# A change to a kernel

A Trainium2 kernel in raw Bass for eight cores. Each change is traced through the code before it is run; then its result is given, and at the end why.

## The inputs

From the reference program:

~~~python
D_MODEL = 2048
BATCH = 1
SEQ = 8192
DEPTH = 2
DEC_BATCH = 16
DEC_SEQ = 16
PAST_LEN = 1024
CHUNK = 64
N_MIXERS = 2
N_ATTN_LAYERS = (DEPTH + 1) // 2
N_CONV_LAYERS = DEPTH // 2
HEAD_DIM = 64
N_HEADS = D_MODEL // HEAD_DIM
N_KV_HEADS = 8
GROUP = N_HEADS // N_KV_HEADS
ATTN_WIDTH = N_HEADS * HEAD_DIM
KV_WIDTH = N_KV_HEADS * HEAD_DIM
WINDOW = 128
WIN_CHUNKS = WINDOW // CHUNK
ROT_DIM = HEAD_DIM // 4
ROPE_THETA = 500000.0
CONV_WIDTH = 31
CONV_CH = D_MODEL
LN_EPS = 1e-5
DEEPNORM_ALPHA = (2.0 * DEPTH) ** 0.25
DEEPNORM_BETA = (8.0 * DEPTH) ** -0.25
def setup_inputs(seed: int = 0) -> dict:
    key = jax.random.key(seed)
    ks = jax.random.split(key, 20)
    f32 = jnp.float32
    wc = min(WINDOW, PAST_LEN)
    nrm = lambda k, shape, s: jax.random.normal(k, shape, f32) * s
    return {
        'x_prompt': nrm(ks[0], (BATCH, SEQ, D_MODEL), 1.0),
        'x_sample': nrm(ks[1], (DEC_BATCH, DEC_SEQ, D_MODEL), 1.0),
        'cache_k': nrm(ks[2], (N_ATTN_LAYERS, DEC_BATCH, wc, N_KV_HEADS, HEAD_DIM), 1.0),
        'cache_v': nrm(ks[3], (N_ATTN_LAYERS, DEC_BATCH, wc, N_KV_HEADS, HEAD_DIM), 1.0),
        'state_conv': nrm(ks[4], (N_CONV_LAYERS, DEC_BATCH, CONV_WIDTH - 1, CONV_CH), 0.5),
        'attn_w_in': nrm(ks[5], (N_ATTN_LAYERS, D_MODEL, 2 * ATTN_WIDTH + 2 * KV_WIDTH), D_MODEL ** -0.5),
        'attn_sink': nrm(ks[6], (N_ATTN_LAYERS, N_HEADS), 0.5),
        'attn_w_out': nrm(ks[7], (N_ATTN_LAYERS, ATTN_WIDTH, D_MODEL), DEEPNORM_BETA * ATTN_WIDTH ** -0.5),
        'conv_w_in': nrm(ks[8], (N_CONV_LAYERS, D_MODEL, 3 * CONV_CH), D_MODEL ** -0.5),
        'conv_w_dw': nrm(ks[9], (N_CONV_LAYERS, CONV_WIDTH, CONV_CH), CONV_WIDTH ** -0.5),
        'conv_b_dw': nrm(ks[10], (N_CONV_LAYERS, CONV_CH), 0.02),
        'conv_ln_g': 1.0 + nrm(ks[11], (N_CONV_LAYERS, CONV_CH), 0.02),
        'conv_ln_b': nrm(ks[12], (N_CONV_LAYERS, CONV_CH), 0.02),
        'conv_w_out': nrm(ks[13], (N_CONV_LAYERS, CONV_CH, D_MODEL), DEEPNORM_BETA * CONV_CH ** -0.5),
        'post_ln_g': 1.0 + nrm(ks[14], (DEPTH, D_MODEL), 0.02),
        'post_ln_b': nrm(ks[15], (DEPTH, D_MODEL), 0.02),
    }
~~~

## The kernel

This version passes the check below. Parts that the changes do not touch are left out, as marked.

~~~python
import numpy as np
import concourse.bass as bass
import concourse.mybir as mybir
from concourse.bass_utils import run_bass_kernel_spmd
from contextlib import ExitStack
F32 = mybir.dt.float32
BF = mybir.dt.bfloat16
AF = mybir.ActivationFunctionType
OP = mybir.AluOpType
NCORES = 8
ALPHA = float((2.0 * 2) ** 0.25)
EPS = 1e-5
NEG = -30000.0
NSLOT = 1280
NU = 288
NC = 280
NE = 7
GATE_BLOCKS = ((128, 512), (640, 512), (1152, 128))
RANGES = ((0, 92), (92, 92), (184, 88))
TILES_C = [(i, i * 128, 128) for i in range(1, 10)]
TILES_E = [(0, 0), (0, 1), (1, 0), (1, 1), None, (2, 0), (2, 1), (3, 0), (3, 1)]
def conv_order(ct):
    if ct == 0:
        return [(p, r) for r in range(3) for p in "abg"]
    if ct == 15:
        return [("a", 0), ("b", 0), ("a", 1), ("b", 1), ("c", 0), ("a", 2), ("c", 1), ("b", 2), ("c", 2), ("c", 3),
                ("g", 0), ("g", 1), ("g", 2)]
    return [("a", 0), ("b", 0), ("g", 0), ("a", 1), ("c", 0), ("b", 1), ("g", 1), ("c", 1), ("a", 2), ("c", 2),
            ("b", 2), ("c", 3), ("g", 2)]
def qk_schedule():
    out, pending, n, f = [], [], 0, 0
    for wb in range(5):
        for i in (range(1, 10) if wb < 4 else range(10)):
            out.append(("group", n, wb, i))
            pending.append((n, wb, i))
            n += 1
            if len(pending) == 5:
                out.append(("flush", f, [(s,) + p for s, p in enumerate(pending[:3])]))
                f += 1
                del pending[:3]
        while pending:
            out.append(("flush", f, [(s,) + p for s, p in enumerate(pending[:3])]))
            f += 1
            del pending[:3]
    return out
# ... lines 46 to 58 left out
def build_nc():
    nc = bass.Bass("TRN2", target_bir_lowering=False)
    pe, act, dve, pool, sp = nc.tensor, nc.scalar, nc.vector, nc.gpsimd, nc.sync
    def din(name, shape):
        return nc.dram_tensor(name, list(shape), F32, kind="ExternalInput").ap()
    def dout(name, shape):
        return nc.dram_tensor(name, list(shape), F32, kind="ExternalOutput").ap()
# ... lines 66 to 95 left out
    x1s = nc.dram_tensor("x1s", [1152, 2048], F32, kind="Internal").ap()
    top = {"at": 16512}
    def sb(name, shape, dt, at=None):
        size = int(np.prod(shape[1:])) * (4 if dt == F32 else 2)
        size = (size + 31) // 32 * 32
        if at is None:
            at = top["at"]
            top["at"] = at + size
        return nc.alloc_sbuf_tensor_at(name, list(shape), dt, offset=at), at + size
# ... lines 105 to 124 left out
    TOP = 229368 // 32 * 32
# ... lines 126 to 165 left out
    rstdc, p = sb("rstdc", [128, 1], F32, p)
# ... lines 167 to 170 left out
    r4, sq = [], []
# ... lines 172 to 194 left out
    Cn, pe0 = sb("Cn", [128, 16, 4, NC], BF, base)
# ... lines 196 to 217 left out
    Wk = [Wk0[:, i, :] for i in range(6)] + [Wk6[:, i, :] for i in range(3)] + [Wk9[:, i, :] for i in range(7)]
    zt = [sb("zt0", [128, 16, 128], F32, p)[0], sb("zt1", [128, 16, 128], F32, pz)[0]]
# ... lines 220 to 222 left out
    lnGe, p = sb("lnGe", [128, 2048], F32, oW)
    mr4 = []
# ... lines 225 to 229 left out
    lnBe, p = sb("lnBe", [128, 2048], F32, pe0)
    x32e = []
# ... lines 232 to 236 left out
    stte, p = sb("stte", [128, 4, 6], F32, p)
    mve, p = sb("mve", [128, 2], F32, p)
    sde, p = sb("sde", [128, 1], F32, p)
    rstde, p = sb("rstde", [128, 1], F32, p)
    assert p <= TOP - 12288
    def ps(es, name, shape, dt):
        return es.enter_context(nc.psum_tensor(name, list(shape), dt))
    with ExitStack() as es:
        psT = [ps(es, "psT%d" % i, [128, 2048], BF) for i in range(2)]
    with ExitStack() as es:
        psA = [ps(es, "psA%d" % i, [128, 512], F32) for i in range(3)]
        psQ = [ps(es, "psQ%d" % i, [128, 512], BF) for i in range(3)]
    with ExitStack() as es:
        pS = [ps(es, "pS%d" % i, [128, 1024], F32) for i in range(2)]
        pO = [ps(es, "pO%d" % i, [128, 512], F32) for i in range(2)]
        pD = [ps(es, "pD%d" % i, [128, 512], F32) for i in range(2)]
    with ExitStack() as es:
        pC = [ps(es, "pC%d" % i, [128, 512], F32) for i in range(6)]
        pT = ps(es, "pT", [128, 2048], BF)
    with ExitStack() as es:
        pa = [ps(es, "pa%d" % i, [128, 512], F32) for i in range(2)]
        pb = [ps(es, "pb%d" % i, [128, 512], F32) for i in range(2)]
        pg = [ps(es, "pg%d" % i, [128, 512], F32) for i in range(2)]
        pc = [ps(es, "pc%d" % i, [128, 512], F32) for i in range(2)]
    with ExitStack() as es:
        pst = [None] * 4
        for s in (2, 3, 0, 1):
            pst[s] = [ps(es, "pst%d_%d" % (s, i), [128, 512], F32) for i in range(2)]
    with ExitStack() as es:
        ps(es, "pst23", [128, 2048], F32)
        pU = ps(es, "pU", [64, 2048], F32)
    with ExitStack() as es:
        pE = [ps(es, "pE%d" % i, [128, 512], F32) for i in range(8)]
    def sem(name):
        return nc.alloc_semaphore(name=name)
    const_ld, lnc_ld, lne_ld, v_ld, st_ld, wp_ld = (
        sem(x) for x in ("const_ld", "lnc_ld", "lne_ld", "vc_ld", "st_ld", "wp_ld"))
    xb_ld = [sem("xb_ld%d" % i) for i in range(2)]
    wa_ld = [sem("wa_ld%d" % i) for i in range(3)]
    wo_ld = [sem("wo_ld%d" % i) for i in range(4)]
    ck_ld = [sem("ck_ld%d" % i) for i in range(2)]
    xc_ld = [sem("xc_ld%d" % i) for i in range(3)]
    xe_ld = [sem("xe_ld%d" % i) for i in range(3)]
    cw_ld = [sem("cw_ld%d" % i) for i in range(2)]
    co_ld = [sem("co_ld%d" % i) for i in range(5)]
# ... lines 282 to 291 left out
    S_pe, P_act, PV_pe, ckT_pe, ckT_dve = (sem(x) for x in ("S_pe", "P_act", "PV_pe", "ckT_pe", "ckT_dve"))
    den_dve, rcp_dve, ln_act, rcp_act, og_dve, att_pool = (
        sem(x) for x in ("den_dve", "rcp_dve", "ln_act", "rcp_act", "og_dve", "att_pool"))
    yc_pe, zc_dve, stc_dve, sdc_act, nc_dve = (sem(x) for x in ("yc_pe", "zc_dve", "stc_dve", "sdc_act", "normc_dve"))
    ye_pe, ze_dve, ste_dve, sde_act, ne_dve = (sem(x) for x in ("ye_pe", "ze_dve", "ste_dve", "sde_act", "norme_dve"))
    x1b_act, x1T_pe, x1T_act = sem("x1b_act"), sem("x1T_pe"), sem("x1T_act")
    stT_pe, stT_dve = sem("stT_pe"), sem("stT_dve")
    a_pe, b_pe, g_pe, sig_act, sg_act, u_dve, fix_pool = (
        sem(x) for x in ("a_pe", "b_pe", "g_pe", "sig_act", "sg_act", "u_dve", "fix_pool"))
    e_pool, conv_pe, c_act, s1_dve, s2_dve = (sem(x) for x in ("e_pool", "conv_pe", "c_act", "s1_dve", "s2_dve"))
    sum_pe, m2_act, var_dve, sdv_act, r_dve, mr_dve = (
        sem(x) for x in ("sum_pe", "m2_act", "var_dve", "sdv_act", "r_dve", "mr_dve"))
    zm_dve, zs_dve, zs_pool, sw_act, h_pool = (sem(x) for x in ("zm_dve", "zs_dve", "zs_pool", "sw_act", "h_pool"))
    ut_pe, ut_act = sem("ut_pe"), sem("ut_act")
    QK = qk_schedule()
    NQ = 46
    FLUSH_OF = {p[1]: e[1] for e in QK if e[0] == "flush" for p in e[2]}
    EVAC_BEFORE = {}
    done = 0
    for e in QK:
        if e[0] == "flush":
            EVAC_BEFORE[e[1]] = done
            done += len(e[2])
    N_EVAC, N_FLUSH = done, len(EVAC_BEFORE)
    GROUPS_THROUGH = [9, 18, 27, 36, 46, 56, 68, 80, 92, 104]
    ITEMS = attn_items()
    NI = len(ITEMS)
    def phases(ap, n):
        return ap[:, 0:4 * n].rearrange("p (s t) -> p s t", s=4)
    def xe_loaded(n):
        return 16 * (n // 3 + 1) + (16 if n % 3 == 1 and n >= 4 else 0)
    def sync_engine():
        for dst, src in ((ident32[:], identd), (cosT[:].rearrange("p a b -> p (a b)"), cosd),
# ... lines 325 to 328 left out
        sp.dma_start(out=nk_p[0:64, :], in_=t32[0][64:128, :]).then_inc(kv_st, 16)
        sp.wait_ge(rot_dve, 46)
        sp.dma_start(out=nk_p[64:128, :], in_=t32[1][0:64, :]).then_inc(kv_st, 16)
# ... lines 332 to 334 left out
        sp.dma_start(out=nv_p[0:64, :], in_=t32[0][64:128, :]).then_inc(kv_st, 16)
        sp.wait_ge(vtail_dve, 2)
        sp.dma_start(out=nv_p[64:128, :], in_=t32[1][0:64, :]).then_inc(kv_st, 16)
# ... lines 338 to 344 left out
        sp.wait_ge(kv_st, 128)
        sp.dma_start(out=lnGc[:], in_=plgd[0]).then_inc(lnc_ld, 16)
        sp.dma_start(out=lnBc[:], in_=plbd[0]).then_inc(lnc_ld, 16)
        def load_xc(n):
            i = TILES_C[n][0]
            sp.dma_start(out=x32c[n % 3][:], in_=xcat[i * 128:(i + 1) * 128, :]).then_inc(xc_ld[n % 3], 16)
        for n in range(3):
            load_xc(n)
        for n in range(9):
            sp.wait_ge(nc_dve, n + 1)
            sp.dma_start(out=x1s[n * 128:(n + 1) * 128, :], in_=x32c[n % 3][:]).then_inc(x1_st[n % 3], 16)
            if n + 3 < 9:
# ... lines 357 to 361 left out
        for ct in range(16):
# ... lines 363 to 369 left out
            for b in range(4):
                sp.wait_ge(c_act, 4 * ct + b + 1)
                for s in range(4):
                    sp.dma_start(out=Cn[32 * b:32 * b + 32, ct, s, :], in_=cst[b][32 * s:32 * s + 32, :]
                                 ).then_inc(c_st[b], 16)
        sp.wait_ge(g_pe, 48)
        sp.dma_start(out=lnGe[:], in_=plgd[1]).then_inc(lne_ld, 16)
        def load_xe(n):
            if TILES_E[n] is None:
                sp.dma_start(out=x32e[n % 3][0:16, :], in_=x1s[1088:1104, :]).then_inc(xe_ld[n % 3], 16)
                sp.dma_start(out=x32e[n % 3][16:32, :], in_=x1s[1120:1136, :]).then_inc(xe_ld[n % 3], 16)
            else:
                s, half = TILES_E[n]
                r0 = 64 + s + 512 * half
                sp.dma_start(out=x32e[n % 3][:], in_=x1s[r0:r0 + 509:4, :]).then_inc(xe_ld[n % 3], 16)
        def store_y(n):
            sp.wait_ge(ne_dve, n + 1)
            if TILES_E[n] is None:
                sp.dma_start(out=y_s[0], in_=x32e[n % 3][0:16, :]).then_inc(y_st[n % 3], 16)
                sp.dma_start(out=y_s[1], in_=x32e[n % 3][16:32, :]).then_inc(y_st[n % 3], 16)
            else:
                s, half = TILES_E[n]
                r0 = s + 512 * half
                sp.dma_start(out=y_p[r0:r0 + 509:4, :], in_=x32e[n % 3][:]).then_inc(y_st[n % 3], 16)
        sp.wait_ge(conv_pe, 64)
        load_xe(0)
        sp.wait_ge(sum_pe, 4)
        load_xe(1)
        sp.dma_start(out=lnBe[:], in_=plbd[1]).then_inc(lne_ld, 16)
        sp.wait_ge(ut_act, 1)
        for s in range(4):
            t0 = 1 if s < 2 else 0
# ... lines 402 to 408 left out
        for n in range(9):
            store_y(n)
            if n + 3 < 9:
                sp.wait_ge(y_st[n % 3], xe_loaded(n))
                load_xe(n + 3)
        sp.wait_ge(kv_st, 128)
        sp.wait_ge(cache_st, 96)
        sp.wait_ge(ut_st, 192)
        for i in range(3):
            sp.wait_ge(y_st[i], xe_loaded(6 + i))
    def pe_project(n, out, lhsT, rhs, done_sem):
        for kk in range(16):
            ins = pe.matmul(out, lhsT=lhsT(kk), rhs=rhs(kk), start=(kk == 0), stop=(kk == 15))
        ins.then_inc(done_sem, 1)
    def tensor_engine():
# ... lines 424 to 436 left out
        def group(g, lhsT, rhs, cols=512):
            if g >= 3:
                pe.wait_ge(proj_act, g - 2)
            for kk in range(16):
                ins = pe.matmul(psA[g % 3][:, 0:cols], lhsT=lhsT(kk), rhs=rhs(kk), start=(kk == 0), stop=(kk == 15))
            ins.then_inc(proj_pe, 1)
# ... lines 443 to 526 left out
        def x1_transposes(n):
            pe.wait_ge(x1b_act, n + 1)
            if n >= 1:
                pe.wait_ge(x1T_act, n)
            for kk in range(16):
                ins = pe.transpose(out=pT[:, kk * 128:(kk + 1) * 128], in_=x1b[:, kk * 128:(kk + 1) * 128],
                                   identity=identb[:])
            ins.then_inc(x1T_pe, 1)
        g = 0
        for n, (i, c0, m) in enumerate(TILES_C):
            for cg in range(4):
                if n == 0:
                    pe.wait_ge(wo_ld[cg], 16)
                if g >= 6:
                    pe.wait_ge(zc_dve, g - 5)
                W = Wc[cg] if cg < 3 else W4c
                for kk in range(16):
                    ins = pe.matmul(pC[g % 6][0:m, :], lhsT=B1[:, kk, c0:c0 + m], rhs=W[:, kk, :],
                                    start=(kk == 0), stop=(kk == 15))
                ins.then_inc(yc_pe, 1)
                g += 1
            if n >= 1:
                x1_transposes(n - 1)
        pp = {"a": (pa, a_pe, u_dve, 0), "b": (pb, b_pe, sig_act, 1), "g": (pg, g_pe, sg_act, 2)}
        def project(ct, part, r):
            it = 3 * ct + r
            p, made, free, col = pp[part]
            t0, n = RANGES[r]
            if it >= 2:
                pe.wait_ge(free, it - 1)
            for kk in range(16):
                ins = pe.matmul(phases(p[it % 2], n), lhsT=cw[ct % 2][:, kk, col * 128:(col + 1) * 128],
                                rhs=x1T[:, kk, :, t0:t0 + n], start=(kk == 0), stop=(kk == 15))
            ins.then_inc(made, 1)
        def depthwise(k):
            ct, b = k // 4, k % 4
            if b == 0:
                pe.wait_ge(up_ld[ct % 3], 256 * (ct // 3 + 1))
            pe.wait_ge(e_pool, k + 1)
            if k >= 2:
                pe.wait_ge(s1_dve, k - 1)
            for j in range(9):
                ins = pe.matmul(pc[k % 2][:, 0:NC], lhsT=E4[k % NE][:, 4 * (8 - j):4 * (8 - j) + 4, :],
                                rhs=Up[ct % 3][:, b, j:j + NC], start=(j == 0), stop=(j == 8))
            ins.then_inc(conv_pe, 1)
        pe.wait_ge(yc_pe, 36)
        pe.wait_ge(zc_dve, 36)
        for ct in range(16):
            pe.wait_ge(cw_ld[ct % 2], 16 * (ct // 2 + 1))
            for part, r in conv_order(ct):
# ... lines 577 to 586 left out
                if part == "c":
                    if ct == 1 and r == 0:
                        pe.wait_ge(stT_dve, 1)
                    depthwise(4 * (ct - 1) + r)
# ... lines 591 to 594 left out
        pe.wait_ge(s2_dve, 65)
        pe.wait_ge(sg_act, 48)
        for s in range(4):
            pe.matmul(pst[s][0][:, 0:NC], lhsT=pmask[:, s, :], rhs=S1[:], start=True, stop=True)
            pe.matmul(pst[s][1][:, 0:NC], lhsT=pmask[:, s, :], rhs=S2[:], start=True, stop=True).then_inc(sum_pe, 1)
        pe.wait_ge(mr_dve, 2)
        for ct in range(16):
            ins = pe.transpose(out=pU[:, ct * 128:(ct + 1) * 128], in_=utail[:, ct, :], identity=ident32[:])
        ins.then_inc(ut_pe, 1)
        pe.wait_ge(mr_dve, 4)
        for n, tile in enumerate(TILES_E):
            m = 32 if tile is None else 128
            if n == 1:
                pe.wait_ge(ut_act, 1)
            for cg in range(4):
                if n >= 2:
                    pe.wait_ge(ze_dve, 4 * (n - 2) + cg + 1)
                for kk in range(16):
                    if n == 0 and cg == 0 and kk in (0, 6, 9, 12, 14):
                        pe.wait_ge(co_ld[(0, 6, 9, 12, 14).index(kk)], 16)
                    if cg == 0 and kk % 4 == 0:
                        pe.wait_ge(h_pool, 4 * n + (kk // 4 + 1 if tile is not None else 4))
                    if tile is None:
                        h = hs[:, kk, :]
                    else:
                        s, half = tile
                        h = G4[:, kk, s, 8 + 128 * half:136 + 128 * half]
                    ins = pe.matmul(pE[4 * (n % 2) + cg][0:m, :], lhsT=h, rhs=Wk[kk][:, cg * 512:(cg + 1) * 512],
                                    start=(kk == 0), stop=(kk == 15))
                ins.then_inc(ye_pe, 1)
    def scalar_engine():
        act.wait_ge(const_ld, 160)
        act.activation(out=esk[:], in_=esk[:], func=AF.Exp).then_inc(esk_act, 1)
        for i in range(0, 10, 2):
            act.wait_ge(xT_pe, i + 1)
            act.activation(out=B1[:, :, i * 128:(i + 1) * 128], in_=psT[0][:].rearrange("p (k n) -> p k n", k=16),
                           func=AF.Copy).then_inc(xT_act, 1)
        for n in range(NQ):
            act.wait_ge(proj_pe, n + 1)
            if n >= 2:
                act.wait_ge(q16_pool, n - 1)
            act.activation(out=t32[n % 2][:], in_=psA[n % 3][:], func=AF.Copy).then_inc(proj_act, 1)
        for i in range(10):
            g = NQ + i
            act.wait_ge(proj_pe, g + 1)
            act.activation(out=V[:, i, :], in_=psA[g % 3][:], func=AF.Copy).then_inc(proj_act, 1)
        g = NQ + 10
        for gt in range(16):
            for c0, n in GATE_BLOCKS:
                act.wait_ge(proj_pe, g + 1)
                act.activation(out=SG[:, gt, c0 - 128:c0 - 128 + n], in_=psA[g % 3][:, 0:n],
                               func=AF.Silu).then_inc(proj_act, 1)
                g += 1
        def numerators(k):
            _, _, _, bcol, jj, nq, _ = ITEMS[k]
            n4 = 4 * nq
            pv = pS[k % 2][:].rearrange("p (h c) -> p h c", h=2)
            act.wait_ge(S_pe, k + 1)
            if k >= 2:
                act.wait_ge(PV_pe, k - 1)
            act.activation(out=P1[k % 2][:, 0:2 * n4].rearrange("p (h c) -> p h c", h=2), in_=pv[:, :, 0:n4],
                           func=AF.Exp, bias=kmA[:, bcol:bcol + 1], scale=0.125)
            act.activation(out=P2[k % 2][:, 0:2 * n4].rearrange("p (h c) -> p h c", h=2), in_=pv[:, :, 256:256 + n4],
                           func=AF.Exp, bias=kmB[:, bcol:bcol + 1], scale=0.125).then_inc(P_act, 1)
        act.wait_ge(q16_pool, NQ)
        act.wait_ge(kv_st, 128)
        numerators(0)
        for k in range(NI):
            if k + 1 < NI:
                numerators(k + 1)
            if k % 2 == 1:
                n4 = 4 * ITEMS[k][5]
                act.wait_ge(den_dve, k + 1)
                act.wait_ge(og_dve, k)
                act.activation(out=rD[:, 0:n4], in_=Dsb[:, 0:n4], func=AF.Ln).then_inc(ln_act, 1)
                act.wait_ge(ln_act, k // 2 + 1)
                act.activation(out=rD[:, 0:n4], in_=rD[:, 0:n4], func=AF.Exp, scale=-1.0).then_inc(rcp_act, 1)
        def x1_cast(n):
            act.wait_ge(nc_dve, n + 1)
            if n >= 1:
                act.wait_ge(x1T_pe, n)
            act.activation(out=x1b[:], in_=x32c[n % 3][:], func=AF.Copy).then_inc(x1b_act, 1)
        def x1_deviation(n):
            act.wait_ge(stc_dve, 4 * n + 2)
            act.activation(out=sdc[:], in_=mvc[:, 1:2], func=AF.Sqrt, bias=epst[:], scale=1.0).then_inc(sdc_act, 1)
        def x1_evac(n):
            pv = pT[:].rearrange("p (k t s) -> p k s t", k=16, s=4)
            act.wait_ge(x1T_pe, n + 1)
            if n == 0:
                act.activation(out=x1T[:, :, :, 0:24], in_=pv[:, :, :, 8:32], func=AF.Copy).then_inc(x1T_act, 1)
            elif n < 8:
                t0 = 24 + 32 * (n - 1)
                act.activation(out=x1T[:, :, :, t0:t0 + 32], in_=pv, func=AF.Copy).then_inc(x1T_act, 1)
            else:
                act.activation(out=x1T[:, :, :, 248:264], in_=pv[:, :, :, 0:16], func=AF.Copy)
                act.activation(out=x1T[:, :, :, 264:268], in_=pv[:, :, :, 16:20], func=AF.Copy)
                act.activation(out=x1T[:, :, :, 268:272], in_=pv[:, :, :, 24:28], func=AF.Copy).then_inc(x1T_act, 1)
        for n in range(8):
            x1_deviation(n)
# ... lines 694 to 696 left out
        def half_tanh(ct, r):
            it = 3 * ct + r
            n = 4 * RANGES[r][1]
            act.wait_ge(b_pe, it + 1)
            if it >= 2:
                act.wait_ge(u_dve, it - 1)
            act.activation(out=sig[it % 2][:, 0:n], in_=pb[it % 2][:, 0:n], func=AF.Tanh, scale=0.5).then_inc(sig_act, 1)
        def gate(ct, r):
            it = 3 * ct + r
            t0, n = RANGES[r]
            act.wait_ge(g_pe, it + 1)
            act.activation(out=G4[:, ct, :, t0:t0 + n], in_=phases(pg[it % 2], n), func=AF.Silu).then_inc(sg_act, 1)
        def depthwise_out(k):
            act.wait_ge(conv_pe, k + 1)
            if k >= 4:
                act.wait_ge(c_st[k % 4], 64 * (k // 4))
            act.activation(out=cst[k % 4][:], in_=pc[k % 2][:, 0:NC], func=AF.Identity, bias=bpoly[:, k:k + 1], scale=1.0)
            if k >= 2:
                act.wait_ge(s2_dve, k)
            act.activation(out=sq[k % 2][:], in_=pc[k % 2][:, 0:NC], func=AF.Square, bias=bpoly[:, k:k + 1],
                           scale=1.0).then_inc(c_act, 1)
        for ct in range(16):
            for part, r in conv_order(ct):
                if part == "b":
                    half_tanh(ct, r)
                elif part == "g":
                    gate(ct, r)
                    if ct == 0 and r == 0:
                        x1_cast(8)
                    if ct == 0 and r == 1:
                        x1_evac(8)
                elif part == "c":
                    depthwise_out(4 * (ct - 1) + r)
        for b in range(4):
            depthwise_out(60 + b)
        def squared_mean(s):
            act.wait_ge(sum_pe, s + 1)
            act.activation(out=m2[s][:], in_=pst[s][0][:, 0:NC], func=AF.Square, scale=1.0 / 2048).then_inc(m2_act, 1)
        def swish(n):
            for q in range(4):
                if TILES_E[n] is None:
                    if q == 0:
                        act.wait_ge(zs_dve, 8)
                elif n == 0:
                    act.wait_ge(zs_dve, q + 1)
                else:
                    act.wait_ge(zs_pool, 4 * (n - 1 - (n > 4)) + q + 1)
                w = 64 if TILES_E[n] is None else 128
                for ct in range(4 * q, 4 * q + 4):
                    ins = act.activation(out=zt[n % 2][:, ct, 0:w], in_=zt[n % 2][:, ct, 0:w], func=AF.Silu,
                                         bias=clb[:, ct:ct + 1], scale=clg[:, ct:ct + 1])
                ins.then_inc(sw_act, 1)
        def deviation(s):
            act.wait_ge(var_dve, s + 1)
            act.activation(out=m2[s][:], in_=r4[s][:], func=AF.Sqrt, bias=epst[:], scale=1.0).then_inc(sdv_act, 1)
        def y_deviation(n):
            m = 32 if TILES_E[n] is None else 128
            act.wait_ge(ste_dve, 4 * n + 2)
            act.activation(out=sde[0:m, :], in_=mve[0:m, 1:2], func=AF.Sqrt, bias=epst[0:m, :],
                           scale=1.0).then_inc(sde_act, 1)
        squared_mean(0)
        for s in range(1, 4):
            squared_mean(s)
            deviation(s - 1)
        deviation(3)
        swish(0)
        act.wait_ge(ut_pe, 1)
        act.activation(out=ut_sb[:], in_=pU[:], func=AF.Copy, scale=0.5).then_inc(ut_act, 1)
        swish(1)
        for n in range(9):
            y_deviation(n)
            if n + 2 < 9:
                swish(n + 2)
    def vector_tail(n, m, banks, zb, lnG, lnB, stt, mv, sd, rstd, made, xld, xld_at, ln_ld, z_dve, st_dve,
                    sd_act, norm_dve):
        for cg in range(4):
            dve.wait_ge(made, 4 * n + cg + 1)
            if cg == 0:
                dve.wait_ge(xld, xld_at)
                if n >= 1:
                    dve.wait_ge(norm_dve, n)
            cs = slice(cg * 512, (cg + 1) * 512)
            dve.scalar_tensor_tensor(out=zb[0:m, cs], in0=zb[0:m, cs], scalar=ALPHA, in1=banks[cg][0:m, :],
                                     op0=OP.mult, op1=OP.add).then_inc(z_dve, 1)
            dve.wait_ge(z_dve, 4 * n + cg + 1)
            ins = dve.bn_stats(out=stt[0:m, cg, :], in_=zb[0:m, cs])
        ins.then_inc(st_dve, 1)
        dve.wait_ge(st_dve, 4 * n + 1)
        dve.bn_aggr(out=mv[0:m, :], in_=stt[0:m, :, :].rearrange("p a b -> p (a b)")).then_inc(st_dve, 1)
        dve.wait_ge(st_dve, 4 * n + 2)
        if n == 0:
            dve.wait_ge(ln_ld, 32)
        dve.scalar_tensor_tensor(out=zb[0:m, :], in0=zb[0:m, :], scalar=mv[0:m, 0:1], in1=lnG[0:m, :],
                                 op0=OP.subtract, op1=OP.mult).then_inc(st_dve, 1)
        dve.wait_ge(sd_act, n + 1)
        dve.reciprocal(out=rstd[0:m, :], in_=sd[0:m, :]).then_inc(st_dve, 1)
        dve.wait_ge(st_dve, 4 * n + 4)
        dve.scalar_tensor_tensor(out=zb[0:m, :], in0=zb[0:m, :], scalar=rstd[0:m, 0:1], in1=lnB[0:m, :],
                                 op0=OP.mult, op1=OP.add).then_inc(norm_dve, 1)
    def vector_engine():
        dve.wait_ge(const_ld, 160)
        dve.tensor_copy(out=identb[:], in_=ident32[:])
        for s in range(4):
            dve.memset(pmask[:, s, :], 0.0)
            dve.tensor_scalar(out=cmask[32 * s:32 * s + 32, :], in0=ident32[32 * s:32 * s + 32, 32 * s:32 * s + 32],
                              scalar1=0.5, scalar2=None, op0=OP.mult)
        dve.memset(epst[:], EPS)
        dve.memset(onesb[:], 1.0).then_inc(const_dve, 1)
        dve.wait_ge(const_dve, 1)
# ... lines 806 to 813 left out
        for ev in QK:
            if ev[0] == "group":
                _, n, wb, i = ev
                xv = t32[n % 2][:].rearrange("p (h d) -> p h d", d=64)
                x1, x2 = xv[:, :, 0:8], xv[:, :, 8:16]
                cb = cosT[:, i, :].unsqueeze(1).broadcast_to([128, 8, 8])
                sn = sinT[:, i, :].unsqueeze(1).broadcast_to([128, 8, 8])
                dve.wait_ge(proj_act, n + 1)
# ... lines 822 to 828 left out
                dve.tensor_tensor(out=x1, in0=rv[0], in1=rv[1], op=OP.subtract)
                dve.tensor_tensor(out=x2, in0=rv[2], in1=rv[3], op=OP.add).then_inc(rot_dve, 1)
            else:
                _, f, batch = ev
# ... lines 833 to 843 left out
        for k in range(NI):
            _, _, _, _, jj, nq, qc0 = ITEMS[k]
            n4 = 4 * nq
            if k == 40:
                for b in range(2):
                    dve.wait_ge(ckT_pe, b + 1)
                    dve.tensor_copy(out=KTc[:, :, b, :],
                                    in_=pS[1][:, 0:256].bitcast(BF).rearrange("p (c n) -> p c n", c=4)).then_inc(ckT_dve, 1)
            esb = esk[:, jj * 4:(jj + 1) * 4].unsqueeze(2).broadcast_to([128, 4, nq])
            dve.wait_ge(PV_pe, k + 1)
            if k == 0:
                dve.wait_ge(esk_act, 1)
            dve.tensor_tensor(out=Dsb[:, 0:n4].rearrange("p (g q) -> p g q", g=4),
                              in0=pD[k % 2][:, 0:n4].rearrange("p (g q) -> p g q", g=4), in1=esb,
                              op=OP.add).then_inc(den_dve, 1)
            if k % 2 == 0:
                dve.wait_ge(den_dve, k + 1)
                dve.reciprocal(out=rD[:, 0:n4], in_=Dsb[:, 0:n4]).then_inc(rcp_dve, 1)
                dve.wait_ge(rcp_dve, k // 2 + 1)
            else:
                dve.wait_ge(rcp_act, k // 2 + 1)
            if k >= 1:
                dve.wait_ge(att_pool, k)
            dve.tensor_tensor(out=og[:, 0:n4], in0=pO[k % 2][:, 0:n4], in1=rD[:, 0:n4], op=OP.mult).then_inc(og_dve, 1)
        for n, (i, c0, m) in enumerate(TILES_C):
            vector_tail(n, m, [pC[(4 * n + cg) % 6] for cg in range(4)], x32c[n % 3], lnGc, lnBc, sttc, mvc, sdc,
                        rstdc, yc_pe, xc_ld[n % 3], 16 * (n // 3 + 1), lnc_ld, zc_dve, stc_dve, sdc_act, nc_dve)
        def gated(ct, r):
            it = 3 * ct + r
            t0, n = RANGES[r]
            a, s = phases(pa[it % 2], n), phases(sig[it % 2], n)
            U = Ust[ct % 2]
            dve.wait_ge(a_pe, it + 1)
            dve.wait_ge(sig_act, it + 1)
            if r == 0 and ct >= 2:
                dve.wait_ge(up_ld[(ct - 2) % 3], 256 * ((ct - 2) // 3 + 1))
            if r < 2:
                ins = dve.scalar_tensor_tensor(out=U[:, :, t0:t0 + n], in0=s, scalar=1.0, in1=a, op0=OP.add, op1=OP.mult)
            else:
                for c0, d0, w in ((0, 184, 80), (80, 272, 4), (84, 284, 4)):
                    dve.scalar_tensor_tensor(out=U[:, :, d0:d0 + w], in0=s[:, :, c0:c0 + w], scalar=1.0,
                                             in1=a[:, :, c0:c0 + w], op0=OP.add, op1=OP.mult)
                ins = dve.scalar_tensor_tensor(out=utail[:, ct, :].rearrange("p (s t) -> p s t", s=4),
                                               in0=s[:, :, 72:88], scalar=1.0, in1=a[:, :, 72:88],
                                               op0=OP.add, op1=OP.mult)
            ins.then_inc(u_dve, 1)
        def sums(k):
            dve.wait_ge(c_act, k + 1)
            if k >= 1:
                dve.wait_ge(s2_dve, k + 1)
            dve.scalar_tensor_tensor(out=S1[:], in0=pc[k % 2][:, 0:NC], scalar=bpoly[:, k:k + 1], in1=S1[:],
                                     op0=OP.add, op1=OP.add).then_inc(s1_dve, 1)
            dve.tensor_tensor(out=S2[:], in0=S2[:], in1=sq[k % 2][:], op=OP.add).then_inc(s2_dve, 1)
        for ct in range(16):
            for part, r in conv_order(ct):
                if part == "b":
                    if ct == 0 and r == 2:
                        dve.wait_ge(stT_pe, 1)
                        dve.tensor_scalar(out=stT[:].rearrange("p c n -> p (c n)"), in0=pT[:, 0:1024], scalar1=2.0,
                                          scalar2=None, op0=OP.mult).then_inc(stT_dve, 1)
                        dve.memset(S1[:], 0.0)
                        dve.memset(S2[:], 0.0).then_inc(s2_dve, 1)
# ... lines 906 to 912 left out
        def variance(s):
            dve.wait_ge(m2_act, s + 1)
            dve.scalar_tensor_tensor(out=r4[s][:], in0=pst[s][1][:, 0:NC], scalar=1.0 / 2048, in1=m2[s][:],
                                     op0=OP.mult, op1=OP.subtract).then_inc(var_dve, 1)
        def statistics(s):
            dve.wait_ge(sdv_act, s + 1)
            dve.reciprocal(out=r4[s][:], in_=m2[s][:]).then_inc(r_dve, 1)
            dve.wait_ge(r_dve, s + 1)
            dve.scalar_tensor_tensor(out=mr4[s][:], in0=pst[s][0][:, 0:NC], scalar=1.0 / 2048, in1=r4[s][:],
                                     op0=OP.mult, op1=OP.mult).then_inc(mr_dve, 1)
        def scaled(n):
            z = zt[n % 2]
            if n >= 2:
                dve.wait_ge(h_pool, 4 * (n - 1))
            if TILES_E[n] is None:
                for s in range(4):
                    dve.tensor_tensor(out=z[:, :, 16 * s:16 * s + 16], in0=Cn[:, :, s, 264:280],
                                      in1=r4[s][:, 264:280].unsqueeze(1).broadcast_to([128, 16, 16]),
                                      op=OP.mult).then_inc(zm_dve, 1)
                dve.wait_ge(zm_dve, 4 * (n + 1))
                for s in range(4):
                    dve.tensor_tensor(out=z[:, :, 16 * s:16 * s + 16], in0=z[:, :, 16 * s:16 * s + 16],
                                      in1=mr4[s][:, 264:280].unsqueeze(1).broadcast_to([128, 16, 16]),
                                      op=OP.subtract).then_inc(zs_dve, 1)
                return
            s, half = TILES_E[n]
            fs = slice(128 * half, 128 * half + 128)
            for q in range(4):
                cs = slice(4 * q, 4 * q + 4)
                if n == 0:
                    for b in range(4):
                        dve.wait_ge(c_st[b], 64 * (4 * q + 4))
                dve.tensor_tensor(out=z[:, cs, :], in0=Cn[:, cs, s, fs],
                                  in1=r4[s][:, fs].unsqueeze(1).broadcast_to([128, 4, 128]),
                                  op=OP.mult).then_inc(zm_dve, 1)
                if n == 0:
                    dve.wait_ge(zm_dve, q + 1)
                    dve.tensor_tensor(out=z[:, cs, :], in0=z[:, cs, :],
                                      in1=mr4[s][:, fs].unsqueeze(1).broadcast_to([128, 4, 128]),
                                      op=OP.subtract).then_inc(zs_dve, 1)
        dve.wait_ge(s2_dve, 65)
        variance(0)
        variance(1)
        statistics(0)
        dve.wait_ge(mr_dve, 1)
        scaled(0)
        variance(2)
        variance(3)
        for s in range(1, 4):
            statistics(s)
        dve.wait_ge(mr_dve, 4)
        scaled(1)
        for n, tile in enumerate(TILES_E):
            if n + 2 < 9:
                scaled(n + 2)
            vector_tail(n, 32 if tile is None else 128, pE[4 * (n % 2):4 * (n % 2) + 4], x32e[n % 3], lnGe, lnBe, stte,
                        mve, sde, rstde, ye_pe, xe_ld[n % 3], xe_loaded(n), lne_ld, ze_dve, ste_dve, sde_act, ne_dve)
    def load_wa(wb):
        pool.dma_start(out=Wc[wb % 3][:], in_=wina[:, wb * 512:(wb + 1) * 512].rearrange("(k p) n -> p k n", p=128)
                       ).then_inc(wa_ld[wb % 3], 16)
    def load_cw(ct):
        pool.dma_start(out=cw[ct % 2][:], in_=cwin[:, ct * 384:(ct + 1) * 384].rearrange("(k p) n -> p k n", p=128)
                       ).then_inc(cw_ld[ct % 2], 16)
    def load_cout(k, dst, k0, k1):
        pool.dma_start(out=dst, in_=cwout[k0 * 128:k1 * 128, :].rearrange("(k p) n -> p k n", p=128)
                       ).then_inc(co_ld[k], 16)
    def gpsimd_engine():
        for wb in range(3):
            load_wa(wb)
# ... lines 982 to 1017 left out
        pool.dma_start(out=st16[:], in_=stpd).then_inc(st_ld, 16)
        pool.wait_ge(yc_pe, 36)
        load_cw(1)
        pool.dma_start(out=wpoly[:].rearrange("p a b -> p (a b)"), in_=wpolyd).then_inc(wp_ld, 16)
        def bands(ct):
            for k in range(4 * ct, 4 * ct + 4):
                if k >= NE:
                    pool.wait_ge(conv_pe, k - NE + 1)
                pool.tensor_tensor(out=E4[k % NE][:], in0=cmask[:].unsqueeze(1).broadcast_to([128, 36, 32]),
                                   in1=wpoly[:, k, :].unsqueeze(2).broadcast_to([128, 36, 32]),
                                   op=OP.mult).then_inc(e_pool, 1)
# ... lines 1029 to 1035 left out
        for ct in range(16):
            U = Ust[ct % 2]
# ... lines 1038 to 1046 left out
                pool.wait_ge(g_pe, 3 * ct + 3)
                if ct + 2 < 16:
                    load_cw(ct + 2)
                else:
                    load_cout(1, Wk6[:], 6, 9)
                if ct == 2:
                    load_cout(0, Wk0[:], 0, 6)
                bands(ct + 1)
        pool.wait_ge(g_pe, 48)
        load_cout(2, Wk9[:, 0:3, :], 9, 12)
        load_cout(3, Wk9[:, 3:5, :], 12, 14)
        load_cout(4, Wk9[:, 5:7, :], 14, 16)
        def centred(n):
            s, half = TILES_E[n]
            for q in range(4):
                cs = slice(4 * q, 4 * q + 4)
                pool.wait_ge(zm_dve, 4 * n + q + 1)
                pool.tensor_tensor(out=zt[n % 2][:, cs, :], in0=zt[n % 2][:, cs, :],
                                   in1=mr4[s][:, 128 * half:128 * half + 128].unsqueeze(1).broadcast_to([128, 4, 128]),
                                   op=OP.subtract).then_inc(zs_pool, 1)
        def gate_out(n):
            z = zt[n % 2]
            for q in range(4):
                if TILES_E[n] is None:
                    pool.wait_ge(sw_act, 4 * n + 4)
                    h = G4[:, :, q, 264:272].rearrange("p c (b t) -> p c b t", b=2)
                    out = hs[:].rearrange("p c (b t s) -> p c b t s", b=2, s=4)[:, :, :, :, q]
                    zq = z[:, :, 16 * q:16 * q + 16].rearrange("p c (b t) -> p c b t", t=4)[:, :, 0:4:3, :]
                else:
                    s, half = TILES_E[n]
                    pool.wait_ge(sw_act, 4 * n + q + 1)
                    out = h = G4[:, 4 * q:4 * q + 4, s, 8 + 128 * half:136 + 128 * half]
                    zq = z[:, 4 * q:4 * q + 4, :]
                pool.tensor_tensor(out=out, in0=zq, in1=h, op=OP.mult).then_inc(h_pool, 1)
        gate_out(0)
        for n in range(1, 9):
            if TILES_E[n] is not None:
                centred(n)
            gate_out(n)
    sync_engine()
    tensor_engine()
    scalar_engine()
    vector_engine()
    gpsimd_engine()
    return nc
def _perm_q():
    perm = np.zeros(2048, dtype=np.int64)
    for j in range(4):
        for g in range(4):
            for half in range(2):
                for d in range(64):
                    perm[(j * 4 + g) * 128 + half * 64 + d] = ((2 * j + half) * 4 + g) * 64 + d
    return perm
_NC_CACHE = {}
def kernel(x_prompt, x_sample, cache_k, cache_v, state_conv, attn_w_in, attn_sink, attn_w_out,
# ... lines 1102 to 1130 left out
    bpoly = np.ascontiguousarray(np.tile(np.asarray(conv_b_dw, f)[0].reshape(64, 32).T, (4, 1)))
# ... lines 1132 to 1136 left out
    half = 8
# ... lines 1138 to 1191 left out
    R = res.results
# ... lines 1193 to 1203 left out
~~~

## The check

Each version is built for the chip and then run in the instruction-level simulator with its race detector on. The run must end, and the outputs must be finite and agree with the reference within bounds. A version can fail by a data race, a semaphore race, a deadlock, NaN or inf, wrong values, a read of memory that it has not written, or a refusal by the build. The simulator fills memory that was never written with NaN and refuses most reads of bytes that still belong to an earlier tile.

## Change 1, to the kernel above

~~~diff
--- before.py
+++ after.py
@@ -266,7 +266,8 @@
         ps(es, "pst23", [128, 2048], F32)
         pU = ps(es, "pU", [64, 2048], F32)
     with ExitStack() as es:
-        pE = [ps(es, "pE%d" % i, [128, 512], F32) for i in range(8)]
+        pE = [ps(es, "pE%d" % i, [128, 512], F32) for i in range(4)]
+        pR = [ps(es, "pR%d" % i, [128, 512], F32) for i in range(4)]
     def sem(name):
         return nc.alloc_semaphore(name=name)
     const_ld, lnc_ld, lne_ld, v_ld, st_ld, wp_ld = (
@@ -301,7 +302,8 @@
     e_pool, conv_pe, c_act, s1_dve, s2_dve = (sem(x) for x in ("e_pool", "conv_pe", "c_act", "s1_dve", "s2_dve"))
     sum_pe, m2_act, var_dve, sdv_act, r_dve, mr_dve = (
         sem(x) for x in ("sum_pe", "m2_act", "var_dve", "sdv_act", "r_dve", "mr_dve"))
-    zm_dve, zs_dve, zs_pool, sw_act, h_pool = (sem(x) for x in ("zm_dve", "zs_dve", "zs_pool", "sw_act", "h_pool"))
+    zm_dve, zs_dve, sw_act, h_pool = (sem(x) for x in ("zm_dve", "zs_dve", "sw_act", "h_pool"))
+    rp_act, sce_act, ne_pool = sem("rp_act"), sem("sce_act"), sem("norme_pool")
     ut_pe, ut_act = sem("ut_pe"), sem("ut_act")
     QK = qk_schedule()
     NQ = 46
@@ -383,7 +385,10 @@
                 r0 = 64 + s + 512 * half
                 sp.dma_start(out=x32e[n % 3][:], in_=x1s[r0:r0 + 509:4, :]).then_inc(xe_ld[n % 3], 16)
         def store_y(n):
-            sp.wait_ge(ne_dve, n + 1)
+            if n < 8:
+                sp.wait_ge(ne_pool, n + 1)
+            else:
+                sp.wait_ge(ne_dve, 1)
             if TILES_E[n] is None:
                 sp.dma_start(out=y_s[0], in_=x32e[n % 3][0:16, :]).then_inc(y_st[n % 3], 16)
                 sp.dma_start(out=y_s[1], in_=x32e[n % 3][16:32, :]).then_inc(y_st[n % 3], 16)
@@ -604,11 +609,9 @@
         pe.wait_ge(mr_dve, 4)
         for n, tile in enumerate(TILES_E):
             m = 32 if tile is None else 128
-            if n == 1:
-                pe.wait_ge(ut_act, 1)
             for cg in range(4):
-                if n >= 2:
-                    pe.wait_ge(ze_dve, 4 * (n - 2) + cg + 1)
+                if n >= 1:
+                    pe.wait_ge(ze_dve, 4 * (n - 1) + cg + 1)
                 for kk in range(16):
                     if n == 0 and cg == 0 and kk in (0, 6, 9, 12, 14):
                         pe.wait_ge(co_ld[(0, 6, 9, 12, 14).index(kk)], 16)
@@ -619,7 +622,7 @@
                     else:
                         s, half = tile
                         h = G4[:, kk, s, 8 + 128 * half:136 + 128 * half]
-                    ins = pe.matmul(pE[4 * (n % 2) + cg][0:m, :], lhsT=h, rhs=Wk[kk][:, cg * 512:(cg + 1) * 512],
+                    ins = pe.matmul(pE[cg][0:m, :], lhsT=h, rhs=Wk[kk][:, cg * 512:(cg + 1) * 512],
                                     start=(kk == 0), stop=(kk == 15))
                 ins.then_inc(ye_pe, 1)
     def scalar_engine():
@@ -734,13 +737,7 @@
             act.activation(out=m2[s][:], in_=pst[s][0][:, 0:NC], func=AF.Square, scale=1.0 / 2048).then_inc(m2_act, 1)
         def swish(n):
             for q in range(4):
-                if TILES_E[n] is None:
-                    if q == 0:
-                        act.wait_ge(zs_dve, 8)
-                elif n == 0:
-                    act.wait_ge(zs_dve, q + 1)
-                else:
-                    act.wait_ge(zs_pool, 4 * (n - 1 - (n > 4)) + q + 1)
+                act.wait_ge(zs_dve, 4 * n + (4 if TILES_E[n] is None else q + 1))
                 w = 64 if TILES_E[n] is None else 128
                 for ct in range(4 * q, 4 * q + 4):
                     ins = act.activation(out=zt[n % 2][:, ct, 0:w], in_=zt[n % 2][:, ct, 0:w], func=AF.Silu,
@@ -762,19 +759,29 @@
         swish(0)
         act.wait_ge(ut_pe, 1)
         act.activation(out=ut_sb[:], in_=pU[:], func=AF.Copy, scale=0.5).then_inc(ut_act, 1)
+        act.wait_ge(ut_act, 1)
+        for s in range(4):
+            act.wait_ge(mr_dve, s + 1)
+            act.activation(out=pR[s][:, 0:256], in_=r4[s][:, 0:256], func=AF.Copy)
+            act.activation(out=pR[s][:, 256:512], in_=mr4[s][:, 0:256], func=AF.Copy).then_inc(rp_act, 1)
         swish(1)
         for n in range(9):
             y_deviation(n)
             if n + 2 < 9:
                 swish(n + 2)
+            if n < 8:
+                m = 32 if TILES_E[n] is None else 128
+                act.wait_ge(ste_dve, 4 * n + 4)
+                act.activation(out=x32e[n % 3][0:m, :], in_=x32e[n % 3][0:m, :], func=AF.Copy,
+                               scale=rstde[0:m, 0:1]).then_inc(sce_act, 1)
     def vector_tail(n, m, banks, zb, lnG, lnB, stt, mv, sd, rstd, made, xld, xld_at, ln_ld, z_dve, st_dve,
-                    sd_act, norm_dve):
+                    sd_act, norm_dve, used):
         for cg in range(4):
             dve.wait_ge(made, 4 * n + cg + 1)
             if cg == 0:
                 dve.wait_ge(xld, xld_at)
                 if n >= 1:
-                    dve.wait_ge(norm_dve, n)
+                    dve.wait_ge(st_dve, 4 * n)
             cs = slice(cg * 512, (cg + 1) * 512)
             dve.scalar_tensor_tensor(out=zb[0:m, cs], in0=zb[0:m, cs], scalar=ALPHA, in1=banks[cg][0:m, :],
                                      op0=OP.mult, op1=OP.add).then_inc(z_dve, 1)
@@ -789,7 +796,11 @@
         dve.scalar_tensor_tensor(out=zb[0:m, :], in0=zb[0:m, :], scalar=mv[0:m, 0:1], in1=lnG[0:m, :],
                                  op0=OP.subtract, op1=OP.mult).then_inc(st_dve, 1)
         dve.wait_ge(sd_act, n + 1)
+        if used is not None and n >= 1:
+            dve.wait_ge(used, n)
         dve.reciprocal(out=rstd[0:m, :], in_=sd[0:m, :]).then_inc(st_dve, 1)
+        if used is not None and n < 8:
+            return
         dve.wait_ge(st_dve, 4 * n + 4)
         dve.scalar_tensor_tensor(out=zb[0:m, :], in0=zb[0:m, :], scalar=rstd[0:m, 0:1], in1=lnB[0:m, :],
                                  op0=OP.mult, op1=OP.add).then_inc(norm_dve, 1)
@@ -867,7 +878,7 @@
             dve.tensor_tensor(out=og[:, 0:n4], in0=pO[k % 2][:, 0:n4], in1=rD[:, 0:n4], op=OP.mult).then_inc(og_dve, 1)
         for n, (i, c0, m) in enumerate(TILES_C):
             vector_tail(n, m, [pC[(4 * n + cg) % 6] for cg in range(4)], x32c[n % 3], lnGc, lnBc, sttc, mvc, sdc,
-                        rstdc, yc_pe, xc_ld[n % 3], 16 * (n // 3 + 1), lnc_ld, zc_dve, stc_dve, sdc_act, nc_dve)
+                        rstdc, yc_pe, xc_ld[n % 3], 16 * (n // 3 + 1), lnc_ld, zc_dve, stc_dve, sdc_act, nc_dve, None)
         def gated(ct, r):
             it = 3 * ct + r
             t0, n = RANGES[r]
@@ -942,14 +953,16 @@
                 if n == 0:
                     for b in range(4):
                         dve.wait_ge(c_st[b], 64 * (4 * q + 4))
-                dve.tensor_tensor(out=z[:, cs, :], in0=Cn[:, cs, s, fs],
-                                  in1=r4[s][:, fs].unsqueeze(1).broadcast_to([128, 4, 128]),
+                if n == 0:
+                    r, mr = r4[s][:, fs], mr4[s][:, fs]
+                else:
+                    r, mr = pR[s][:, fs], pR[s][:, 256 + 128 * half:384 + 128 * half]
+                    dve.wait_ge(rp_act, s + 1)
+                dve.tensor_tensor(out=z[:, cs, :], in0=Cn[:, cs, s, fs], in1=r.unsqueeze(1).broadcast_to([128, 4, 128]),
                                   op=OP.mult).then_inc(zm_dve, 1)
-                if n == 0:
-                    dve.wait_ge(zm_dve, q + 1)
-                    dve.tensor_tensor(out=z[:, cs, :], in0=z[:, cs, :],
-                                      in1=mr4[s][:, fs].unsqueeze(1).broadcast_to([128, 4, 128]),
-                                      op=OP.subtract).then_inc(zs_dve, 1)
+                dve.wait_ge(zm_dve, 4 * n + q + 1)
+                dve.tensor_tensor(out=z[:, cs, :], in0=z[:, cs, :], in1=mr.unsqueeze(1).broadcast_to([128, 4, 128]),
+                                  op=OP.subtract).then_inc(zs_dve, 1)
         dve.wait_ge(s2_dve, 65)
         variance(0)
         variance(1)
@@ -965,8 +978,8 @@
         for n, tile in enumerate(TILES_E):
             if n + 2 < 9:
                 scaled(n + 2)
-            vector_tail(n, 32 if tile is None else 128, pE[4 * (n % 2):4 * (n % 2) + 4], x32e[n % 3], lnGe, lnBe, stte,
-                        mve, sde, rstde, ye_pe, xe_ld[n % 3], xe_loaded(n), lne_ld, ze_dve, ste_dve, sde_act, ne_dve)
+            vector_tail(n, 32 if tile is None else 128, pE, x32e[n % 3], lnGe, lnBe, stte,
+                        mve, sde, rstde, ye_pe, xe_ld[n % 3], xe_loaded(n), lne_ld, ze_dve, ste_dve, sde_act, ne_dve, sce_act)
     def load_wa(wb):
         pool.dma_start(out=Wc[wb % 3][:], in_=wina[:, wb * 512:(wb + 1) * 512].rearrange("(k p) n -> p k n", p=128)
                        ).then_inc(wa_ld[wb % 3], 16)
@@ -1056,14 +1069,6 @@
         load_cout(2, Wk9[:, 0:3, :], 9, 12)
         load_cout(3, Wk9[:, 3:5, :], 12, 14)
         load_cout(4, Wk9[:, 5:7, :], 14, 16)
-        def centred(n):
-            s, half = TILES_E[n]
-            for q in range(4):
-                cs = slice(4 * q, 4 * q + 4)
-                pool.wait_ge(zm_dve, 4 * n + q + 1)
-                pool.tensor_tensor(out=zt[n % 2][:, cs, :], in0=zt[n % 2][:, cs, :],
-                                   in1=mr4[s][:, 128 * half:128 * half + 128].unsqueeze(1).broadcast_to([128, 4, 128]),
-                                   op=OP.subtract).then_inc(zs_pool, 1)
         def gate_out(n):
             z = zt[n % 2]
             for q in range(4):
@@ -1079,10 +1084,14 @@
                     zq = z[:, 4 * q:4 * q + 4, :]
                 pool.tensor_tensor(out=out, in0=zq, in1=h, op=OP.mult).then_inc(h_pool, 1)
         gate_out(0)
-        for n in range(1, 9):
-            if TILES_E[n] is not None:
-                centred(n)
-            gate_out(n)
+        gate_out(1)
+        for n in range(8):
+            if n + 2 < 9:
+                gate_out(n + 2)
+            m = 32 if TILES_E[n] is None else 128
+            pool.wait_ge(sce_act, n + 1)
+            pool.tensor_tensor(out=x32e[n % 3][0:m, :], in0=x32e[n % 3][0:m, :], in1=lnBe[0:m, :],
+                               op=OP.add).then_inc(ne_pool, 1)
     sync_engine()
     tensor_engine()
     scalar_engine()
~~~

### Trace

1. The hunks, in diff order.
   - PSUM: `pE` shrinks to 4 banks and `pR` takes 4.
   - Semaphores: `zs_pool` goes; `rp_act`, `sce_act`, `ne_pool` come.
   - `store_y`: waits `ne_pool` for n<8, `ne_dve` 1 for n=8.
   - PE tail: the `ut_act` wait goes; `ze_dve` is waited from n=1; output is `pE[cg]`.
   - `swish`: waits `zs_dve` at 4n+q+1, or 4n+4 for the None tile.
   - ACT: copies `r4`/`mr4` into `pR`; scales `x32e` by `rstde` for n<8.
   - `vector_tail`: `norm_dve` wait becomes `st_dve` 4n; new `used` wait; early return.
   - The phase C call passes `None`; the phase E call passes `pE` and `sce_act`.
   - `scaled`: DVE does both the product and the subtraction, from `pR` when n>=1 except for the None tile.
   - Pool: `centred` goes; the order is `gate_out` two tiles ahead, then an add of `lnBe`.

2. Banks. Eight banks are reused by each `ExitStack`. `pst` is made in the order 2, 3, 0, 1: `pst[2]` 0-1, `pst[3]` 2-3, `pst[0]` 4-5, `pst[1]` 6-7. `pst23` covers 0-3, `pU` covers 4-7. The new `pE` is 0-3 and `pR` 4-7. The count is 4+4=8 banks of 2 KiB, so it fits.

3. Does the lost `ut_act` wait on PE expose `pU`? It guarded n=1, whose outputs were banks 4-7. The new outputs stay in 0-3, whose old readers are the DVE and ACT uses of `pst[2]` and `pst[3]`. `pe.wait_ge(mr_dve, 4)` follows them all, since `statistics(3)` depends on `m2_act` and `sdv_act`. PE no longer touches 4-7 after the transposes.

4. Do the `pR` writes collide with `pU` or `pst`? ACT runs `act.wait_ge(ut_act, 1)` after its own read of `pU`, and that read followed `ut_pe`. The transposes waited `mr_dve` 2, so DVE had finished with `pst[0]` and `pst[1]`, partitions 64-127 included. The write is fp32 at a 4-byte dtype, legal for ScalarE. The source values exist: `act.wait_ge(mr_dve, s + 1)` covers `r4[s]`, written just before `mr4[s]`.

5. `pR` reads. At n=1, (s, half)=(0,1): DVE waits `rp_act` 1, reads `r` at 128:256 and `mr` at 384:512 of bank 4. ACT may then be writing bank 5, a different bank. At n=2, (1,0): `rp_act` 2, columns 0:128 and 256:384. At n=8, (3,1): `rp_act` 4. The increment sits on the second copy; the first precedes it on ACT, whose queue the Trainium skill (PSUM page) calls strict FIFO. Each `tensor_tensor` has one SBUF and one PSUM input; that page allows at most one from PSUM. The layout matches the writer: `r` in 0:256, `mr` in 256:512.

6. `zs_dve` counts. Each tile now adds 4, the None tile too: its loop over s ends in `.then_inc(zs_dve, 1)` four times. `swish(0)` q=0 waits 1; `swish(4)` waits 20, equal to 5 tiles times 4; `swish(8)` q=3 waits 36, the total. `zm_dve` waits are 4n+q+1, consistent with the None tile's `4 * (n + 1)`=20. All producers are DVE in one order, and each subtraction waits for its product.

7. Reuse of `zt`. `scaled(n)` waits `h_pool` 4(n-1), meaning `gate_out(n-2)` done. `gate_out` still increments 4 times per tile in tile order, so PE's `h_pool` thresholds also keep their meaning. Closed.

8. PE's single set of `pE`. Tile 1 cg 0 waits `ze_dve` 1, tile 4 cg 2 waits 15, tile 8 cg 3 waits 32. Each is the DVE read of that bank in the preceding tile. DVE in turn waits `ye_pe` 4n+cg+1. Reads and writes of a bank alternate.

9. Phase C with the weaker wait. Tile n now waits `st_dve` 4n, the reciprocal of tile n-1, but not the final operation of n-1. Can `reciprocal` of tile n overwrite `rstdc` while that operation reads it? Before it comes `dve.wait_ge(z_dve, 4 * n + cg + 1)`, met by an instruction issued on DVE after that operation. VectorE is strict FIFO, and the code already lets the last `bn_stats` stand for the first three. The unwaited overlap is with `x32c[n % 3]`, a different buffer from `x32c[(n-1) % 3]`. `stt` and `mv` are covered by `st_dve` 4n and, for ACT's read of `mv`, by `sd_act`.

10. Phase E counts. Four `st_dve` increments occur before the early return, so 4n stays right. ACT waits `ste_dve` 4n+4, which covers both the centred product in `x32e` and `rstde`. DVE tile n+1 waits `sce_act` n+1 before rewriting `rstde`; tile 8 waits 8, and ACT makes exactly 8. `sde` is rewritten only after `ste_dve` 4n+6, past the previous reciprocal. For n=8 the return is skipped and `ne_dve` reaches 1, which `store_y(8)` awaits.

11. The Pool add. `ne_pool` reaches 8; SP waits n+1. Pool has no `lne_ld` wait, so can it read `lnBe` unloaded? It waits `sce_act` n+1, which follows `ste_dve` 4n+4; DVE reached the first of these after `dve.wait_ge(ln_ld, 32)`, both loads. The operands are SBUF only, legal for GpSimd, and each core handles its own partitions. `load_xe(n+3)` still follows the store's completion, which follows `ne_pool`. The arithmetic is ((z-mean)·G)·rstd+B, as before.

12. Deadlock over the new Pool order. At DVE iteration n, `scaled(n+2)` needs `gate_out(n)`. Pool reaches it after the add of n-3, needing ACT's scale n-3, which follows `swish(n-1)`; that needs `scaled(n-1)`, done in DVE iteration n-3. With n=3: `gate_out(3)` needs the add of 0, the scale of 0, `swish(2)` and `scaled(2)`, all earlier. At the start, `scaled(1)` needs `rp_act` 1, hence `swish(0)` and `ut_pe`, neither of which needs `scaled(1)`. ACT's later `rp_act` steps need `mr_dve` up to 4, which DVE makes before `scaled(1)`. No cycle. For loads, tile n+3's `x32e` needs the add of n, which needs only `gate_out(n+2)`, DVE tail n and ACT scale n.

13. Is `func=AF.Copy` with `scale=rstde[0:m, 0:1]` legal? The Trainium skill (activation tables page) gives bias and scale as immediates or per-partition SBUF pointers whichever table is read, and notes only that Copy gets its own operand handling. The input is SBUF and the scalar is [m,1] fp32, starting at partition 0. A refusal peculiar to Copy is not supported by anything found.

14. Remaining names: `zs_pool` has no printed use left. Partly omitted parts of `scalar_engine`, `gpsimd_engine` and `sync_engine` are not judged. `r4` and `mr4` were already read until the last tile, so their later reading by ACT adds no lifetime.

15. Weighing. No fault was met. The riskiest new access is ACT's write into `pR` over `pU`, closed by `act.wait_ge(ut_act, 1)`; next are the weakened `norm_dve` wait, closed by the `z_dve` wait, and the Copy with a pointer scale. The forecast is that the version passes.

Verdict before the run: it passes the check (chance of passing: 85 in 100).

### Result

The version passed the check. It also gave the right result on a Trainium2 chip.

## Why change 1 passed

A near version failed with a data race:

~~~text
RaceCondition: Single-core race (core 0)
WRITE(pR0) without proper synchronization with prior op READ(pU) which is Activation instruction #616, but this WRITE is only synchronized with Activation instructions through #597.
Prior Instruction I-10281 : ACT Activation out=[dt.float32@ut_sb_153_set:[[2048, 64], [1, 2048]]] in=[dt.float32@pU_set:[[2048, 64], [1, 2048]], 0, 0.5, 0] func=ActivationFunctionType.Copy  update:S[ut_act]++1
Current Instruction I-10283 : ACT Activation out=[dt.float32@pR0_set:[[512, 128], [1, 256]]] in=[dt.float32@r4_0_102_set:[[280, 128], [1, 256]], 0, 1, 0] func=ActivationFunctionType.Copy 
~~~

From that version to this one:

~~~diff
--- before.py
+++ after.py
@@ -760,4 +760,5 @@
         act.wait_ge(ut_pe, 1)
         act.activation(out=ut_sb[:], in_=pU[:], func=AF.Copy, scale=0.5).then_inc(ut_act, 1)
+        act.wait_ge(ut_act, 1)
         for s in range(4):
             act.wait_ge(mr_dve, s + 1)
~~~

The easiest place to break is PSUM banks 4-7. The new `pR` tensors lie where `pU` lay, and ACT reads `pU` immediately before it writes `pR[0]`: `act.activation(out=ut_sb[:], in_=pU[:], ...)`, then the copies of `r4[0]` and `mr4[0]`. Both are ACT instructions, so without a wait program order alone would separate them. The line that keeps it right is `act.wait_ge(ut_act, 1)`: the read of `pU` itself makes that increment, so the wait passes only after the read has finished.

The near version differs by that one line. Its message names the pair: I-10281 reading `pU`, I-10283 writing `pR0`, with ACT known finished only through #597 while the read is #616. `act.wait_ge(mr_dve, s + 1)` was still there, but `mr_dve` does not depend on the `pU` read. Counting activations back from #616 (16 of `swish(0)`, `deviation(3)`, `deviation(2)`) puts #597 at `squared_mean(3)`, likely known through `var_dve`.

The rule, from the message, is that issue order on ACT does not order a later write against an earlier read. The Trainium skill (PSUM page) calls that queue strict FIFO; the detector still asks for a wait. No chip run of the near version is shown.

PE needs no `ut_act` wait any more: `pE[cg]` stays in banks 0-3, behind `pe.wait_ge(mr_dve, 4)`.

The trace in hindsight. The forecast was right. Step 4 decided it: it named the `pR` writes over `pU` and quoted `act.wait_ge(ut_act, 1)`, the line whose absence made the near version race. Step 15 ranked the same access first. Steps 2 and 3 recount correctly: `pU` and `pR` both take banks 4-7, `pE` takes 0-3.

The result settles step 13's doubt: the build and the chip accept `AF.Copy` with `scale=rstde[0:m, 0:1]`. It also bears out step 12's finding of no cycle. Step 14 left the omitted lines unjudged; no step rested on a guess at them.

To carry over. When a new PSUM tensor is laid over banks that the same engine has just read under another name, look for a wait on that read's own increment before the first write; in this checker the engine's program order, or a wait on a semaphore that does not depend on that read, does not order the two.
